# A change to a kernel

A Trainium2 kernel in raw Bass. Each change is traced through the code before it is run; then its result is given, and at the end why.

## The inputs

From the reference program:

~~~python
D_MODEL = 1024
BATCH = 1
SEQ = 1024
DEPTH = 1
DEC_BATCH = 8
DEC_SEQ = 1
PAST_LEN = 2048
PAGE_SIZE = 128
HEAD_DIM = 64
A_HEADS = 8
KV_HEADS = 2
GROUP = A_HEADS // KV_HEADS
CMP_STRIDE = 16
CMP_LEN = 2 * CMP_STRIDE
SEL_BLOCK = 64
N_SELECT = 16
WINDOW = 512
Q_BLOCK = 128
ATTN_SCALE = HEAD_DIM ** -0.5
B_HEADS = 8
B_DK = 128
B_DV = 64
HGRN_CHUNK = 32
D_FF = 4 * D_MODEL
DEEPNORM_ALPHA = (2.0 * DEPTH) ** 0.25
DEEPNORM_BETA = (8.0 * DEPTH) ** -0.25
LN_EPS = 1e-5
NEG = -1e30
FORCE = 1e6
Q_A = A_HEADS * HEAD_DIM
KV_A = 2 * KV_HEADS * HEAD_DIM
GATE_A = 3 * A_HEADS
Q_B = B_HEADS * B_DK
F_B = B_HEADS * B_DK
I_B = B_HEADS * B_DV
G_B = B_HEADS * B_DV
MERGE = 2 * D_MODEL
SPLITS = (Q_A, KV_A, KV_A, KV_A, GATE_A, Q_B, F_B, I_B, G_B, MERGE)
D_IN = Q_A + 3 * KV_A + GATE_A + Q_B + F_B + I_B + G_B + MERGE
kernel_name = 'nsa_hgrn2_deepnorm_hybrid_step'
~~~

The reference program's inputs, by name, type and shape:

~~~text
x_prompt: float32 [1, 1024, 1024]
x_sample: float32 [8, 1, 1024]
cache_cmp_kv: float32 [1, 160, 128, 2, 2, 64]
cache_sel_kv: float32 [1, 160, 128, 2, 2, 64]
cache_win_kv: float32 [1, 8, 512, 2, 2, 64]
state_hgrn: float32 [1, 8, 8, 128, 64]
page_table: int32 [8, 16]
w_in: float32 [1, 1024, 6424]
cmp_w: float32 [1, 2, 32, 64, 64]
cmp_pos: float32 [1, 2, 32, 64]
hgrn_lb_logits: float32 [2, 1024]
hgrn_norm_g: float32 [1, 64]
w_br_a: float32 [1, 512, 1024]
w_br_b: float32 [1, 512, 1024]
w_out: float32 [1, 1024, 1024]
ln1_g: float32 [1, 1024]
ln1_b: float32 [1, 1024]
w_up: float32 [1, 1024, 4096]
w_down: float32 [1, 4096, 1024]
ln2_g: float32 [1, 1024]
ln2_b: float32 [1, 1024]
~~~

## The kernel

This version passes the check below. Parts that the changes do not touch are left out, as marked.

~~~python
from contextlib import ExitStack
import numpy as np
import concourse.bass as bass
from concourse import mybir
F32 = mybir.dt.float32
F32R = mybir.dt.float32r
BF16 = mybir.dt.bfloat16
I32 = mybir.dt.int32
U32 = mybir.dt.uint32
ALU = mybir.AluOpType
ACT = mybir.ActivationFunctionType
AX = mybir.AxisListType
P = 128
D = 1024
KD = D // P
SEQ = 1024
NQ = SEQ // P
NB = 8
T = SEQ + NB
HD = 64
GROUPS = 2
PAGES = 16
PAST = 2048
STRIDE = 16
NCMP_P = SEQ // STRIDE
NCMP_S = PAST // STRIDE
CMP_LEN = 32
WINDOW = 512
SEL_BLOCK = 64
N_SELECT = 16
NBLK_S = PAST // SEL_BLOCK + 1
HG = 8
DV = 64
CH = 32
NCH = SEQ // CH
F_FF = 4096
NEG = -1e30
FORCE = 1e6
LN_EPS = 1e-5
ALPHA = 2.0 ** 0.25
NROW = NB * 8
C_QA, C_GLA, C_QB = 0, 1280, 1304
C_FB, C_IB, C_GB, C_MG = C_QB + 1024, C_QB + 2048, C_QB + 2560, C_QB + 3072
CONSTS = {}
def constants():
    parts = {}
    def put(name, a):
        full = np.zeros((P, int(np.prod(a.shape[1:]))), np.float32)
        full[:a.shape[0]] = a.reshape(a.shape[0], -1)
        parts[name] = full
# ... lines 51 to 79 left out
def positions():
    end = STRIDE * np.arange(NCMP_P) + CMP_LEN - 1
    return np.concatenate([np.arange(SEQ), end, end]).astype(np.float32)[None, :]
def block_order():
    b = np.arange(NBLK_S)
    return np.ascontiguousarray(np.broadcast_to(b[None, None, :] < b[None, :, None], (16, NBLK_S, NBLK_S)), np.float32)
def decode_biases():
    slope = 2.0 ** -(np.arange(NROW) % 8 + 1.0)
    l, c = np.arange(STRIDE), np.arange(NCMP_S)
    sel = slope[:, None, None] * (STRIDE * c[None, None, :] + l[None, :, None] - PAST)
    wpos = PAST - WINDOW + 4 * np.arange(P)[None, None, :] + np.arange(4)[None, :, None]
    win = np.where(PAST - wpos < WINDOW, slope[:, None, None] * (wpos - PAST), NEG)
    cmp = np.where(c < NCMP_S - 1, slope[:, None] * (STRIDE * c + CMP_LEN - 1 - PAST), NEG)
    zero = np.zeros((NROW, 1))
    return np.concatenate([sel.reshape(NROW, -1), zero, win.reshape(NROW, -1), zero, cmp], axis=1).astype(np.float32)
class Steps:
    def __init__(self, eng, sem):
        self.eng, self.sem, self.n = eng, sem, 0
    def __call__(self, ins):
        ins.then_inc(self.sem, 1)
        self.n += 1
        self.eng.wait_ge(self.sem, self.n)
def hybrid_step(nc, x_p, x_s, c_cmp, c_sel, c_win, state, table, w_in, cmp_w, cmp_pos, lb_logits, norm_g,
                w_br_a, w_br_b, w_out, ln1_g, ln1_b, w_up, w_down, ln2_g, ln2_b, consts, kpos, dbias, before_d,
                y_p, y_s_out, cmp_p, sel_p, win_p, hg_p, cmp_s, sel_s, win_s, hg_s):
    with ExitStack() as ctx:
        def sb(name, shape, dt=F32):
            return ctx.enter_context(nc.sbuf_tensor(name, shape, dt))
        def sem(name):
            return ctx.enter_context(nc.semaphore(name))
        NC_ = consts.shape[1]
        K = sb("consts_sb", [P, NC_])
        def const(name, rows=P):
            at, n = CONSTS[name]
            return K[0:rows, at:at + n]
# ... lines 115 to 117 left out
        def mask(name, i=0, n=P):
            at = CONSTS[name][0] + i * n
            return masks[:, at:at + n]
# ... lines 121 to 124 left out
        WR = 4
        wring_at = (nc.sbuf_base + 31) // 32 * 32
        wring = sb("wring", [P, WR, KD, P])
        ARENA = 32200
        arena_at = (nc.sbuf_base + 31) // 32 * 32
        arena = sb("arena", [P, ARENA])
        PS = ctx.enter_context(nc.psum_tensor("PS", [P, 8, 512], F32))
        def rounded(name, base, at, *dims):
            assert base + 4 * (at + int(np.prod(dims))) <= arena_at + 4 * ARENA
            return nc.alloc_sbuf_tensor_at(name, [P, *dims], F32R, offset=base + 4 * at)
        def view(at, *dims, rows=P):
            n = int(np.prod(dims))
            assert at + n <= ARENA, (at, n)
            v = arena[0:rows, at:at + n]
            names = "abcd"[:len(dims)]
            if len(dims) > 1:
                v = v.rearrange(f"p ({' '.join(names)}) -> p {' '.join(names)}",
                                **{names[i]: dims[i] for i in range(1, len(dims))})
            return v
        o = 0
        gates = view(o, NQ + 1, 24); o += (NQ + 1) * 24
        cw2 = view(o, 2, 8, P); o += 2 * 8 * P
        cpos = view(o, 2, 16); o += 32
        cb = view(o, 2, rows=HD); o += 2
        small = view(o, 64); o += 64
        kvd = view(o, 768, rows=NB); o += 768
        qbd = view(o, NB, NROW); o += NB * NROW
# ... lines 152 to 162 left out
        PT = [view(o, 2, 512)]
# ... lines 164 to 168 left out
        o_q1 = o; o += SEQ
        pr = view(o, 2, SEQ); o += 2 * SEQ
        o_kvtok = o_kept + 10 * T
        xhA = rounded("x_high_att", arena_at, o_kvtok, KD, T)
        xl = rounded("x_low", xT_at, 0, KD, T)
        whA = rounded("w_high_att", arena_at, o_kvtok + KD * T, 2, KD, P)
        wl = rounded("w_low", wring_at, 0, WR, KD, P)
        k1 = rounded("k_high_twice", arena_at, o_k, 2, 2, SEQ)
        k2 = [[rounded(f"k_low{br}{g}", arena_at, o_kept + tile * T, SEQ) for g, tile in enumerate(tiles)]
              for br, tiles in enumerate(((7, 6), (9, 8)))]
        kc1 = rounded("kc_high_twice", arena_at, o_kc, 2, NCMP_P)
        kc2 = rounded("kc_low", arena_at, o, 2, NCMP_P)
        q1 = [rounded("q_high_low0", arena_at, o_q, SEQ), rounded("q_high_low1", arena_at, o_q1, SEQ)]
        q2 = [rounded("q_high0", arena_at, o_q + SEQ, SEQ), rounded("q_high1", arena_at, o_kept + 4 * T, SEQ)]
        ph = sem("phase_done")
        c_in, mk_act = sem("consts_loaded"), sem("masks_ready")
        x_in = [sem(f"x_in{i}") for i in range(3)]
        xt_ps, xt_act, xt_dve = sem("xt_turned"), sem("xt_copied_act"), sem("xt_copied_dve")
        w_in_s = [sem(f"w_loaded{i}") for i in range(WR)]
        u_ps, u_act = sem("unit_chunk_ready"), sem("unit_chunk_copied")
        wh_act, wl_dve = sem("weight_high_parts"), sem("weight_low_parts")
        x_dve, x_pool = sem("x_whole_again_dve"), sem("x_whole_again_pool")
        kt_ps, kt_dve = sem("kv_turned"), sem("kv_copied")
        kv_out, shift_out = sem("kv_stored"), sem("window_shifted")
        cw_in = sem("cmp_weights_loaded")
        cp_ps, cp_act, cp_dve = sem("cmp_parts_ready"), sem("cmp_copied_act"), sem("cmp_steps_dve")
        kc_act, kc_dve = sem("compressed_k_high"), sem("compressed_k_low")
        ka_act, ka_dve, ka_pool, pos_in = sem("k_high_staged"), sem("k_low_staged"), sem("positions_staged"), sem("positions_loaded")
        q_s, ss_ps, e_act, m_dve, p_dve, q_row = (sem("q_staged"), sem("scores_ready"), sem("exp_done"), sem("max_done"),
                                      sem("probs_scaled"), sem("slope_row_set"))
        dch = sem("dve_steps")
        t_ps, t_act, t_dve, pv_ps, o_act = (sem("probs_turned"), sem("probs_copied_act"), sem("probs_copied_dve"),
                                            sem("pv_groups_done"), sem("attn_out_copied"))
        def toks(t):
            return P if t < NQ else NB
        wv = w_in[0].rearrange("(k p) c -> p k c", p=P)
        wv = (wv[:, 0:4], wv[:, 4:8])
        units = [(wv, C_QA + P * i, P, hA[:, i, :], ACT.Copy) for i in range(10)]
        units += [(wv, C_GLA, 24, hG, ACT.Sigmoid)]
        NU_ATT = len(units)
        CHUNKS = [(T // 3 * i, T // 3) for i in range(3)]
        def unit_out(x, m, cn):
            return PS[0:m, x % 5, 0:cn]
        NJ = 16 * NQ
        NOUT = 4 * NQ
        def job(j):
            pair, i, wc, two = j // 32, j // 4 % NQ, j // 2 % 2, j % 2
            return 2 * pair + two, i, wc
        def blocks(j):
            h, i, wc = job(j)
            if not wc:
                return [(0, P * b, P, P * b) for b in range(i + 1)]
            lo = max(0, i - 4)
            return [(1, P * b, P, P * (b - lo)) for b in range(lo, i + 1)] + [(2, 0, NCMP_P, 640)]
        def groups(j):
            bl = blocks(j)
            return [bl[:4]] + ([bl[4:]] if len(bl) > 4 else [])
        first_group = [0]
        second_groups = [0]
        for j in range(NJ):
            first_group.append(first_group[-1] + len(groups(j)))
            second_groups.append(second_groups[-1] + len(groups(j)) - 1)
        def evacuations(gr):
            full = sum(n == P for _, _, n, _ in gr)
            return [(P, 0, P * full)] * (full > 0) + [(NCMP_P, P * full, P * (full + 1))] * (full < len(gr))
        def exps(j):
            return 6 * (j // 4) + (1, 2, 4, 6)[j % 4]
        NSEL, NWIN = PAST + 1, WINDOW + 1
# ... lines 237 to 264 left out
        before = view(o, NBLK_S, NBLK_S, rows=16)
# ... lines 266 to 270 left out
        def xt_of(n, c, par, g):
            return xt2[HD * par:HD * (par + 1), n % 2, 1024 * c:1024 * (c + 1)].rearrange(
                "p (q g n) -> p q g n", q=4, g=2)[:, :, g, :]
# ... lines 274 to 311 left out
        U_IB, U_H = NU_ATT, NU_ATT + 8
# ... lines 313 to 322 left out
        BY_ACT = (0, 1, 4, 5, 6, 7)
        def wstep(h, s):
            return 20 * (h // 2) + 9 * (h % 2) + s
        wsteps = [(h, s) for h in range(HG) for s in range(11 if h % 2 else 9)]
        for i, (h, s) in enumerate(wsteps):
            assert wstep(h, s) == i
        def copied(i):
            mine = wsteps[i][1] in BY_ACT
            return (w_act if mine else w_dve), sum((s in BY_ACT) == mine for _, s in wsteps[:i + 1])
        xr = view(0, 2, D)
        mT = view(4 * T, KD, T)
# ... lines 334 to 356 left out
        NG = F_FF // (2 * P)
        U_M = len(units)
# ... lines 359 to 362 left out
        U_U = len(units)
# ... lines 364 to 367 left out
        NM = 3 * KD
# ... lines 369 to 382 left out
        def unit_done(n):
            if n < U_M:
                return u_ps, 3 * (n + 1)
            if n < U_U:
                i, part = (n - U_M) // 3, (n - U_M) % 3
                return g_ps, 4 * (3 * i + 2) + (1, 2, 4)[part]
            return u_ps, 3 * (n + 1 - (U_U - U_M))
        SPLITS_M, SPLITS_U = NU_ATT, NU_ATT + 2 * KD
        block = ctx.enter_context(nc.Block())
        @block.sync
        def _(sp):
            def load_unit(n):
                v, c, m, _, _ = units[n]
                if n >= WR:
                    sp.wait_ge(*unit_done(n - WR))
                for half in range(2):
                    sp.dma_start(wring[:, n % WR, 4 * half:4 * half + 4, 0:m], v[half][:, :, c:c + m]
                                 ).then_inc(w_in_s[n % WR], 16)
            sp.dma_start(K[:, :], consts).then_inc(c_in, 16)
            sp.dma_start(posrow, kpos).then_inc(pos_in, 16)
            for t in range(NQ + 1):
                if t >= 3:
                    sp.wait_ge(xt_ps, 2 * (t - 2))
                src = x_p[0, P * t:P * (t + 1), :] if t < NQ else x_s[:, 0, :]
                sp.dma_start(xs[0:toks(t), t % 3, :], src).then_inc(x_in[t % 3], 16)
                if t < WR:
# ... lines 409 to 446 left out
            for b in range(NB):
                n = 32 + b
                if b < 2:
                    sp.wait_ge(v_s, 15 + b)
                    sp.wait_ge(d_ps, 2 * 16 * 2 + 2 * (15 + b))
                else:
                    sp.wait_ge(d_ps, 96 + b - 1)
                sp.dma_start(raw[:, b % 2, 0:1024].rearrange("p (l c) -> p l c", l=4),
# ... lines 455 to 489 left out
            for t in range(NQ + 1):
                if t >= 2:
                    sp.wait_ge(f_dve, t - 1)
                src = x_p[0, P * t:P * (t + 1), :] if t < NQ else x_s[:, 0, :]
                sp.dma_start(xr[0:toks(t), t % 2, :], src).then_inc(xr_in[t % 2], 16)
            for g in range(NG):
# ... lines 496 to 508 left out
            for t in range(NQ + 1):
                sp.wait_ge(y_s, t + 1)
                dst = y_p[0, P * t:P * (t + 1), :] if t < NQ else y_s_out[:, 0, :]
                sp.dma_start(dst, x1[0:toks(t), t, :]).then_inc(y_out, 16)
            sp.wait_ge(y_out, 16 * (NQ + 1))
        def split_product(pe, out, wh, wlow, xh, xlow):
            tiles = len(wh)
            for k in range(tiles):
                for i, (w, x) in enumerate(((wh[k], xh[k]), (wh[k], xlow[k]), (wlow[k], xh[k]))):
                    mm = pe.matmul(out, w, x, start=(k == 0 and i == 0), stop=(k == tiles - 1 and i == 2))
            return mm
        def split_high(act, n, dst):
            m = units[n][2]
            act.wait_ge(w_in_s[n % WR], 32 * (n // WR + 1))
            act.activation(dst[:, :, 0:m], wring[:, n % WR, :, 0:m], ACT.Copy).then_inc(wh_act, 1)
        def split_low(dve, n, q, high):
            m = units[n][2]
            dve.wait_ge(wh_act, q + 1)
            dve.tensor_tensor(wl[:, n % WR, :, 0:m], wring[:, n % WR, :, 0:m], high[:, :, 0:m].bitcast(F32), ALU.subtract
                              ).then_inc(wl_dve, 1)
        def unit_matmuls(pe, n):
            v, c, m, _, _ = units[n]
            pe.wait_ge(w_in_s[n % WR], 32 * (n // WR + 1))
            for ci, (c0, cn) in enumerate(CHUNKS):
# ... lines 533 to 535 left out
                if n < NU_ATT:
                    mm = split_product(pe, unit_out(x, m, cn), [whA[:, n % 2, k, 0:m] for k in range(KD)],
                                       [wl[:, n % WR, k, 0:m] for k in range(KD)],
                                       [xhA[:, k, c0:c0 + cn] for k in range(KD)],
                                       [xl[:, k, c0:c0 + cn] for k in range(KD)])
                else:
                    for k in range(KD):
                        mm = pe.matmul(unit_out(x, m, cn), wring[:, n % WR, k, 0:m], xT[:, k, c0:c0 + cn],
# ... lines 544 to 546 left out
        def _(pe):
# ... lines 548 to 593 left out
            def scores(j):
                h, i, wc = job(j)
                if j % 16 == 0:
                    pe.wait_ge(q_s, 4 * (j // 16 + 1))
                    pe.wait_ge(q_row, 4 * (j // 16 + 1))
                if j % 64 == 0:
                    pe.wait_ge(ka_act, 2 * (h // 4 + 1))
                    pe.wait_ge(ka_dve, 4 * (h // 4 + 1))
                    pe.wait_ge(ka_pool, (2, 5)[h // 4])
                if j == 0:
                    pe.wait_ge(mk_act, 1)
                if j == 2:
                    pe.wait_ge(kc_act, 1)
                    pe.wait_ge(kc_dve, 2)
                    pe.wait_ge(ka_pool, 3)
                if j >= 2:
                    pe.wait_ge(e_act, exps(j - 2))
                qa, qb = q1[h % 2][:, P * i:P * (i + 1)], q2[h % 2][0:65, P * i:P * (i + 1)]
                g = h // 4
                if not wc:
                    spans = [(0, g, k0, min(512, P * (i + 1) - k0), k0) for k0 in range(0, P * (i + 1), 512)]
                else:
                    lo, n = P * max(0, i - 4), P * min(i + 1, 5)
                    spans = [(1, g, lo + k0, min(512, n - k0), k0) for k0 in range(0, n, 512)]
                n = spans[-1][3] + spans[-1][4]
                adds = [(n - P, mask("causal"))] + ([(0, mask("winlow"))] if wc and i >= 4 else [])
                for br, g, k0, n, col in spans:
                    out = PS[:, 2 * (j % 2) + col // 512, col % 512:col % 512 + n]
                    pe.matmul(out, qa, k1[:, br, g, k0:k0 + n], start=True, stop=False)
                    mine = [(c, m) for c, m in adds if col <= c < col + n]
                    mm = pe.matmul(out, qb, k2[br][g][0:65, k0:k0 + n], start=False, stop=True)
                    for c, m in mine:
                        mm = pe.matmul(PS[:, 2 * (j % 2) + c // 512, c % 512:c % 512 + P], mask("ident"), m, start=False,
                                       stop=True, skip_group_check=True)
                if wc:
                    pe.matmul(PS[:, 2 * (j % 2) + 1, 128:128 + NCMP_P], qa, kc1[:, g, :], start=True, stop=False)
                    mm = pe.matmul(PS[:, 2 * (j % 2) + 1, 128:128 + NCMP_P], qb, kc2[0:65, g, :], start=False, stop=True)
                    mm = pe.matmul(PS[:, 2 * (j % 2) + 1, 128:128 + NCMP_P], mask("ident"), mask("cmpmask", i, NCMP_P), start=False, stop=True,
                                   skip_group_check=True)
                mm.then_inc(ss_ps, 1)
            def turn(j, gi):
                h, i, wc = job(j)
                if gi == 0:
                    pe.wait_ge(p_dve, j + 1)
                    if j >= 1:
                        pe.wait_ge(t_act, j)
                else:
                    if second_groups[j] >= 1:
                        pe.wait_ge(t_dve, second_groups[j])
                for b, (br, k0, n, col) in enumerate(groups(j)[gi]):
                    mm = pe.transpose(PS[0:n, 4 + gi, P * b:P * (b + 1)], pr[:, j % 2, col:col + n], ident)
                mm.then_inc(t_ps, 1)
            def pv(n):
                h, i, wc = job(2 * n)
                g, j1 = h // 4, 2 * n + 1
                pe.wait_ge(t_act, j1 + 1)
                pe.wait_ge(t_dve, second_groups[j1 + 1])
                if wc == 0 and n >= 4:
                    pe.wait_ge(o_act, n // 2 - 1)
                bl = blocks(2 * n)
                for b, (br, k0, r, col) in enumerate(bl):
                    if br == 2:
                        v = vcN[:, g, :]
                    else:
                        at = 384 + 256 * br + HD * g
                        v = kvtok[:, k0 // P, at:at + HD]
                    for two in range(2):
                        mm = pe.matmul(PS[HD * two:HD * (two + 1), 6 + i % 2, 0:P], v[0:r, :],
                                       PT[(2 * n + two) % 3][0:r, b // 4, P * (b % 4):P * (b % 4 + 1)],
                                       start=(wc == 0 and b == 0), stop=(wc == 1 and b == len(bl) - 1),
                                       skip_group_check=True)
                mm.then_inc(pv_ps, 1)
            scores(0)
            scores(1)
            for j in range(NJ + 1):
                if j + 2 < NJ:
                    scores(j + 2)
                if j < NJ:
                    for gi in range(len(groups(j))):
                        turn(j, gi)
# ... lines 674 to 678 left out
            pe.matmul(PS[:, 7, 0:NB], const("pagespread", PAGES), tabf, start=True, stop=True).then_inc(pe_r, 1)
            pe.matmul(PS[0:NROW, 6, 0:24], const("ownT", NB), gates[0:NB, NQ, :], start=True, stop=True).then_inc(pe_r, 1)
            def cmp_turn(n):
                pe.wait_ge(raw_in[n % 2], 16 * (n // 2 + 1))
                for a, (c, par, q) in enumerate((c, par, q) for c in range(2) for par in range(2) for q in range(4)):
                    if a % 4 == 0 and n >= 1:
                        pe.wait_ge((cx_act, cx_dve)[c], 4 * (n - 1) + 2 * (par + 1))
                    at = 256 * (2 * q + par) + P * c
                    mm = pe.transpose(PS[:, a // 4, P * (a % 4):P * (a % 4 + 1)], raw[:, n % 2, at:at + P], ident)
                    if a % 4 == 3:
                        mm.then_inc(d_ps, 1)
            def cmp_products(n):
                b, half = n // 2, n % 2
                pe.wait_ge(cx_act, 4 * (n + 1))
                pe.wait_ge(cx_dve, 4 * (n + 1))
                if half == 0 and b >= 2:
                    pe.wait_ge(vc_s, b - 1)
                for c in range(2):
                    for q in range(4):
                        mm = pe.matmul(PS[:, 4 + 2 * (b % 2) + c, 0:256], cw2[:, c, 4 * half + q, :],
                                       xt2[:, n % 2, 256 * (4 * c + q):256 * (4 * c + q + 1)],
                                       start=(half == 0 and q == 0), stop=(half == 1 and q == 3))
                mm.then_inc(dc_ps, 1)
# ... lines 702 to 721 left out
            def sel_turn(n):
                m = n - 16
                pe.wait_ge(raw_in[n % 2], 16 * (n // 2 + 1))
                for a in range(8):
                    if a % 4 == 0:
                        if m >= 1:
                            pe.wait_ge((d_act, d_dve)[a // 4], m)
                    mm = pe.transpose(PS[:, 4 + a // 4, P * (a % 4):P * (a % 4 + 1)],
                                      raw[:, n % 2, 256 * a:256 * a + P], ident)
                    if a % 4 == 3:
                        mm.then_inc(d_ps, 1)
            def sel_scores(m):
                b, half = m // 2, m % 2
                for s in range(2):
                    pe.wait_ge((d_act, d_dve)[s], m + 1)
                    pe.matmul(PS[0:NROW, 2 * half + s, :], qbd[:, b, :], ktd[:, s, :], start=(b == 0),
                              stop=(b == NB - 1)).then_inc(sc_ps, 1)
# ... lines 739 to 803 left out
            def wbank(h, s):
                i = wstep(h, s)
                if i >= 3:
                    pe.wait_ge(*copied(i - 3))
                return 5 + i % 3
            def turn_out(h):
                pe.wait_ge(on_s, h + 1)
                for s in (9, 10):
                    bank = wbank(h, s)
                    for j in range(4):
                        mm = pe.transpose(PS[:, bank, P * j:P * (j + 1)], onb[:, 4 * (s - 9) + j, :], ident)
                    mm.then_inc(w_ps, 1)
# ... lines 816 to 901 left out
            def turn_x1(t):
                n = toks(t)
                pe.wait_ge(x1_s, t + 1)
                for half in range(2):
                    if t >= 2:
                        pe.wait_ge(x1l_dve, 2 * (t - 2) + half + 1)
                    for j in range(4):
                        k = 4 * half + j
                        mm = pe.transpose(PS[:, 4 + 2 * (t % 2) + half, P * j:P * j + n], x1[0:n, t, P * k:P * (k + 1)],
                                          ident[0:n, 0:n])
                    mm.then_inc(xt1_ps, 1)
# ... lines 913 to 928 left out
            def up(i):
                n = U_U + i
                pe.wait_ge(wl_dve, SPLITS_U + i + 1)
                for ci, (c0, cn) in enumerate(CHUNKS):
                    x = 3 * i + ci
                    if x >= 5:
                        pe.wait_ge(relu_act, x - 4)
                    split_product(pe, unit_out(x, P, cn), [whM[:, i % 2, k] for k in range(KD)],
                                  [wl[:, n % WR, k] for k in range(KD)], [x1h[:, k, c0:c0 + cn] for k in range(KD)],
                                  [xl[:, k, c0:c0 + cn] for k in range(KD)]).then_inc(u_ps, 1)
# ... lines 939 to 958 left out
        def _(act):
# ... lines 960 to 970 left out
            def unit_copy(n):
                v, c, m, dst, fn = units[n]
                for ci, (c0, cn) in enumerate(CHUNKS):
                    act.wait_ge(u_ps, 3 * n + ci + 1)
                    act.activation(dst[0:m, c0:c0 + cn], unit_out(3 * n + ci, m, cn), fn).then_inc(u_act, 1)
# ... lines 976 to 980 left out
            def stage_q(n):
                cols = slice(512 * (n % 2), 512 * (n % 2 + 1))
                if n >= 2:
                    act.wait_ge(ss_ps, 16 * (n - 1))
                for two in range(2):
                    q = hA[HD * two:HD * (two + 1), n // 2, cols]
                    act.activation(q1[two][HD * two:HD * (two + 1), cols], q, ACT.Copy, scale=HD ** -0.5).then_inc(q_s, 1)
                    act.activation(q2[two][0:HD, cols], q, ACT.Copy, scale=HD ** -0.5).then_inc(q_s, 1)
            def stage_k(g):
                for br in range(2):
                    act.activation(k1[0:HD, br, g, :], hA[HD * g:HD * (g + 1), 6 + 2 * br, 0:SEQ], ACT.Copy
                                   ).then_inc(ka_act, 1)
            act.wait_ge(kt_ps, 2 * (NQ + 1))
            stage_k(0)
# ... lines 995 to 1001 left out
            def exp(j):
                h, i, wc = job(j)
                sc = PS[:, 2 * (j % 2):2 * (j % 2) + 2, :].rearrange("p a n -> p (a n)")
                act.wait_ge(m_dve, j + 1)
                if j >= 2:
                    act.wait_ge(t_ps, first_group[j - 1])
                if not wc:
                    n = P * (i + 1)
                    act.activation(pr[:, j % 2, 0:n], sc[:, 0:n], ACT.Exp,
                                   bias=small[:, 16 * (j % 4):16 * (j % 4) + 1],
                                   accum_out=small[:, 16 * (j % 4) + 4:16 * (j % 4) + 5]).then_inc(e_act, 1)
                else:
                    for w, (c0, n) in enumerate(((0, P * min(i + 1, 5)), (640, NCMP_P))):
                        act.activation(pr[:, j % 2, c0:c0 + n], sc[:, c0:c0 + n], ACT.Exp, bias=small[:, 16 * (j % 4) + w:16 * (j % 4) + w + 1],
                                       accum_out=small[:, 16 * (j % 4) + 4 + w:16 * (j % 4) + 5 + w]).then_inc(e_act, 1)
            def out(n):
                pair, i = n // NQ, n % NQ
                act.wait_ge(pv_ps, 2 * n + 2)
                act.activation(aT[:, pair, P * i:P * (i + 1)], PS[:, 6 + i % 2, 0:P], ACT.Copy).then_inc(o_act, 1)
# ... lines 1021 to 1026 left out
            for j in range(NJ):
# ... lines 1028 to 1031 left out
                for e, (r, c0, c1) in enumerate(ev):
                    ins = act.activation(PT[j % 3][0:r, 0, c0:c1], PS[0:r, 4, c0:c1], ACT.Copy)
                    if e == len(ev) - 1:
                        ins.then_inc(t_act, 1)
                if j + 2 < NJ:
                    exp(j + 2)
                if j % 4 == 2 and j >= 6:
# ... lines 1039 to 1046 left out
            def part1(b):
                act.wait_ge(dc_ps, 2 * b + 2)
                if b >= 1:
                    act.wait_ge(kv_d, b)
                act.activation(tmp1, PS[HD:P, 4 + 2 * (b % 2):6 + 2 * (b % 2), 0:256].rearrange(
                    "p c (g n) -> p c g n", g=2), ACT.Copy).then_inc(kv_a, 1)
# ... lines 1053 to 1076 left out
            for b in range(NB):
                act.wait_ge(d_ps, 96 + b + 1)
                act.wait_ge(sc_ps, (31, 32)[b] if b < 2 else 33 + b - 1)
                act.activation(ktd[:, b % 2, :], PS[:, 4 + b % 2, :], ACT.Copy).then_inc(d_act, 1)
            act.wait_ge(dve_r, 7)
# ... lines 1082 to 1094 left out
            def step_copy(h, s):
                i = wstep(h, s)
                act.wait_ge(w_ps, i + 1)
                dst = kkt[:, 4 * s:4 * s + 4, :] if s < 2 else Ub[:, 8 * (s - 4):8 * (s - 3), :]
                if s == 0 and h >= 1:
                    act.wait_ge(w_ps, wstep(h - 1, 7) + 1)
                if s == 4:
                    act.wait_ge(vt_ps, NQ + 1)
                    if h >= 1:
                        act.wait_ge(s_s, NCH * h)
                act.activation(dst, PS[:, 5 + i % 3, :].rearrange("p (a n) -> p a n", n=dst.shape[2]), ACT.Copy
                               ).then_inc(w_act, 1)
            ra = Steps(act, r_act)
            def decay(h):
                act.wait_ge(hf, h + 1)
                if h >= 1:
                    act.wait_ge(hk, h)
                act.activation(lfb, fT[:, h % 2, 0:SEQ], ACT.Ln).then_inc(hl, 1)
                act.wait_ge(hs, h + 1)
                act.activation(lfb, lcb, ACT.Exp, scale=-1.0).then_inc(he, 1)
                act.wait_ge(he, 2 * h + 1)
                act.activation(lcb, lcb, ACT.Exp).then_inc(he, 1)
# ... lines 1117 to 1157 left out
            def rstd_of(t):
                n = toks(t)
                act.wait_ge(ln_v, t + 1)
                ra2(act.activation(rstd[0:n, 0:1], mv[0:n, 1:2], ACT.Ln, bias=epsb[0:n, :]))
                ra2(act.activation(rstd[0:n, 1:2], rstd[0:n, 0:1], ACT.Exp, scale=-0.5))
# ... lines 1163 to 1199 left out
        def _(dve):
# ... lines 1201 to 1216 left out
            for t in range(NQ + 1):
                n = toks(t)
                dve.wait_ge(kt_ps, 2 * t + 1)
                kv = kvtok[:, t, :] if t < NQ else kvd
                dve.tensor_copy(kv[0:n, 0:512], PS[0:n, 4 + 2 * (t % 2), :]).then_inc(kt_dve, 1)
                dve.wait_ge(kt_ps, 2 * t + 2)
                dve.tensor_copy(kv[0:n, 512:768], PS[0:n, 5 + 2 * (t % 2), 0:256]).then_inc(kt_dve, 1)
                dve.tensor_copy(gates[0:n, t, :], PS[0:n, 5 + 2 * (t % 2), 256:280]).then_inc(kt_dve, 1)
            def low_k(g):
                for br in range(2):
                    k = hA[HD * g:HD * (g + 1), 6 + 2 * br, 0:SEQ]
                    dve.tensor_copy(k1[HD:P, br, g, :], k).then_inc(ka_dve, 1)
                    dve.wait_ge(ka_act, 2 * g + br + 1)
                    dve.wait_ge(ka_dve, 4 * g + 2 * br + 1)
                    dve.tensor_tensor(k2[br][g][0:HD, :], k, k1[HD * g:HD * (g + 1), br, g, :].bitcast(F32), ALU.subtract
                                      ).then_inc(ka_dve, 1)
            def slope_row(n):
                cols = slice(512 * (n % 2), 512 * (n % 2 + 1))
                if n >= 2:
                    dve.wait_ge(ss_ps, 16 * (n - 1))
                for two in range(2):
                    dve.tensor_scalar(q2[two][64:65, cols], const("fresh")[64:65, cols], 0.0, 2.0 ** -(2 * (n // 2) + two + 1),
                                      ALU.mult, ALU.add).then_inc(q_row, 1)
                    dve.wait_ge(q_s, 4 * n + 2 * two + 1)
                    at, to = slice(HD * two, HD * (two + 1)), slice(HD * (1 - two), HD * (2 - two))
                    dve.scalar_tensor_tensor(out=q1[two][to, cols], in0=hA[at, n // 2, cols], scalar=HD ** -0.5,
                                             in1=q1[two][at, cols].bitcast(F32), op0=ALU.mult, op1=ALU.subtract
                                             ).then_inc(q_row, 1)
            dve.wait_ge(kt_ps, 2 * (NQ + 1))
            low_k(0)
# ... lines 1247 to 1263 left out
            slope_row(0)
            slope_row(1)
            steps = Steps(dve, dch)
            def mark(ins):
                ins.then_inc(dch, 1)
                steps.n += 1
            def maxima(j):
                h, i, wc = job(j)
                dve.wait_ge(ss_ps, j + 1)
                sc = PS[:, 2 * (j % 2):2 * (j % 2) + 2, :].rearrange("p a n -> p (a n)")
                nm = small[:, 16 * (j % 4):16 * (j % 4) + 4]
                n = P * (i + 1) if not wc else P * min(i + 1, 5)
                if wc:
                    ins = dve.tensor_reduce(nm[:, 1:2], sc[:, 640:704], AX.X, ALU.max, negate=True)
                    if i == 0:
                        steps(ins)
                        steps(dve.tensor_scalar(nm[:, 1:2], nm[:, 1:2], 1e29, None, ALU.min))
                    else:
                        mark(ins)
                dve.tensor_reduce(nm[:, 0:1], sc[:, 0:n], AX.X, ALU.max, negate=True).then_inc(m_dve, 1)
            def scale(j):
                h, i, wc = job(j)
                dve.wait_ge(e_act, exps(j))
                sm = small[:, 16 * (j % 4):16 * (j % 4) + 16]
                w = 2 if wc else 1
                if wc and i == 0:
                    steps(dve.tensor_scalar(sm[:, 5:6], sm[:, 5:6], 1e-30, None, ALU.max))
                steps(dve.reciprocal(sm[:, 8:8 + w], sm[:, 4:4 + w]))
                gt = gates[:, i, 3 * h:3 * h + 3]
                if wc:
                    mark(dve.tensor_scalar(pr[:, j % 2, 640:704], pr[:, j % 2, 640:704], sm[:, 9:10], gt[:, 0:1], ALU.mult, ALU.mult))
                n = P * (i + 1) if not wc else P * min(i + 1, 5)
                dve.tensor_scalar(pr[:, j % 2, 0:n], pr[:, j % 2, 0:n], sm[:, 8:9], gt[:, 1 + wc:2 + wc], ALU.mult, ALU.mult
                                  ).then_inc(p_dve, 1)
            def second(j):
                if len(groups(j)) < 2:
                    return
                dve.wait_ge(t_ps, first_group[j] + 2)
                if j >= 3:
                    dve.wait_ge(pv_ps, (j - 3) // 2 + 1)
                ev = evacuations(groups(j)[1])
                for e, (r, c0, c1) in enumerate(ev):
                    ins = dve.tensor_copy(PT[j % 3][0:r, 1, c0:c1], PS[0:r, 5, c0:c1])
                    if e == len(ev) - 1:
                        ins.then_inc(t_dve, 1)
            maxima(0)
            maxima(1)
            scale(0)
            for j in range(NJ):
                if j + 2 < NJ:
                    maxima(j + 2)
                if j + 1 < NJ:
                    scale(j + 1)
                second(j)
                if j == 2:
                    low_k(1)
                if j % 16 == 4 and 1 <= j // 16 < 7:
                    slope_row(j // 16 + 1)
            ds = Steps(dve, dst2)
            ds(dve.memset(qbd[:, :, :], 0.0))
            qf = qbd.rearrange("p b r -> p (b r)")
# ... lines 1325 to 1346 left out
            def blocks_of(b):
                dve.wait_ge(kv_a, b + 1)
                if b >= 2:
                    dve.wait_ge(vc_ps, b - 1)
                for c in range(2):
                    for g in range(2):
                        dst = kcd[:, b, :] if c == 0 else vct[:, b % 2, :]
                        ins = dve.scalar_tensor_tensor(
                            out=dst[HD * g:HD * (g + 1), 0:NCMP_S - 1],
                            in0=PS[0:HD, 4 + 2 * (b % 2) + c, NCMP_S * g:NCMP_S * (g + 1) - 1],
                            scalar=cb[0:HD, c:c + 1], in1=tmp1[:, c, g, 1:NCMP_S], op0=ALU.add, op1=ALU.add)
                ins.then_inc(kv_d, 1)
            def cmp_v(b):
                dve.wait_ge(vc_ps, b + 1)
                dve.tensor_copy(vcd[:, b, :], PS[:, 4 + 2 * (b % 2), 256:384]).then_inc(vc_s, 1)
# ... lines 1362 to 1380 left out
            ds(dve.tensor_scalar(dsm[:, 6:7], dsm[:, 3:4], 1e-30, None, ALU.max))
            ds(dve.reciprocal(dsm[:, 7:8], dsm[:, 6:7]))
            rs(dve.tensor_scalar(P_cmp, P_cmp, dsm[:, 7:8], None, ALU.mult))
            dve.wait_ge(pe_r, 4)
# ... lines 1385 to 1416 left out
            dve.wait_ge(act_r, 3)
            ds(dve.reciprocal(dsm[:, 8:10], dsm[:, 4:6]))
            ds(dve.tensor_tensor(dsm[:, 10:12], dsm[:, 8:10], grow[:, 1:3], ALU.mult))
            ds(dve.tensor_scalar(P_sel, P_sel, dsm[:, 10:11], None, ALU.mult))
# ... lines 1421 to 1448 left out
            hv(dve.tensor_tensor(lbt[:, 5, :], lbt[:, 3, :], lbt[:, 4, :], ALU.add))
            hv(dve.reciprocal(lbt[:, 2, :], lbt[:, 5, :]))
            hv(dve.tensor_tensor(lbt[:, 0, :], lbt[:, 3, :], lbt[:, 2, :], ALU.mult))
            hv(dve.tensor_scalar(lbt[:, 1, :], lbt[:, 0, :], -1.0, 1.0, ALU.mult, ALU.add))
# ... lines 1453 to 1455 left out
            for t in range(NQ + 1):
                n = toks(t)
                dve.wait_ge(vt_ps, t + 1)
                dve.tensor_copy(vt[:, t, :] if t < NQ else vdec, PS[0:n, 5 + t % 3, :]).then_inc(vt_dve, 1)
            maskb = const("hgmask").bitcast(U32)
            def turned_out(h):
                for s in (9, 10):
                    i = wstep(h, s)
                    dve.wait_ge(w_ps, i + 1)
                    c0 = 512 * (s - 9)
                    dve.scalar_tensor_tensor(out=rT[:, h // 2, c0:c0 + 512], in0=PS[:, 5 + i % 3, :], scalar=ngt[:, 0:1],
                                             in1=gbs[:, h // 2, c0:c0 + 512], op0=ALU.mult, op1=ALU.mult
                                             ).then_inc(w_dve, 1)
# ... lines 1469 to 1491 left out
            for h in range(HG):
# ... lines 1493 to 1500 left out
                for c in range(NCH):
# ... lines 1502 to 1505 left out
                    if c == 0:
                        ins = dve.tensor_copy(Sb[:, 0, :], Ub[:, 0, :])
                    else:
                        ins = dve.scalar_tensor_tensor(out=Sb[:, c, :], in0=Sb[:, c - 1, :], scalar=dec[:, c:c + 1],
                                                       in1=Ub[:, c, :], op0=ALU.mult, op1=ALU.add)
# ... lines 1511 to 1554 left out
            def x_low(k):
                dve.wait_ge(xh_act, k + 1)
                dve.tensor_tensor(xl[:, k, :], xT[:, k, :], xhM[:, k, :].bitcast(F32), ALU.subtract).then_inc(xl_dve, 1)
# ... lines 1558 to 1576 left out
            def norm(t, done):
                n = toks(t)
                y = x1[0:n, t, :]
                lc(dve.bn_stats(stats[0:n, 0, :], y[:, 0:512]))
                lc(dve.bn_stats(stats[0:n, 1, :], y[:, 512:D]))
                dve.bn_aggr(mv[0:n, :], stats[0:n, :, :]).then_inc(ln_v, 1)
                dve.wait_ge(ln_r, 2 * (t + 1))
                lc(dve.tensor_scalar(y, y, mv[0:n, 0:1], rstd[0:n, 1:2], ALU.subtract, ALU.mult))
                lc(dve.tensor_tensor(y, y, lng[0:n, 0, :], ALU.mult))
                dve.tensor_tensor(y, y, lng[0:n, 1, :], ALU.add).then_inc(done, 1)
            def x1_low(t):
                for half in range(2):
                    dve.wait_ge(xt1_act, 2 * t + half + 1)
                    at = (slice(None), slice(4 * half, 4 * half + 4), slice(P * t, P * t + toks(t)))
                    dve.tensor_tensor(xl[at], PS[:, 4 + 2 * (t % 2) + half, :].rearrange("p (j n) -> p j n", j=4)[:, :, 0:toks(t)],
                                      x1h[at].bitcast(F32), ALU.subtract).then_inc(x1l_dve, 1)
# ... lines 1593 to 1613 left out
            def square(i):
                u = uT[(i // 2) % 2][:, i % 2, 0, :]
                dve.wait_ge(relu_act, 3 * (i + 1))
                dve.tensor_tensor(u, u, u, ALU.mult).then_inc(sq_dve, 1)
            def hidden_low(i):
                g = i // 2
                dve.wait_ge(uh_act, i + 1)
                dve.tensor_tensor(uR[g % 2][:, i % 2, 0, :], uT[g % 2][:, i % 2, 0, :],
                                  uR[g % 2][:, i % 2, 1, :].bitcast(F32), ALU.subtract).then_inc(ul_dve, 1)
            def weights_low(i):
                if i < F_FF // P:
                    split_low(dve, U_U + i, SPLITS_U + i, whM[:, i % 2])
            def moments(t):
                n = toks(t)
                for half in range(2):
                    lc(dve.bn_stats(stats2[0:n, t, half, :], x1[0:n, t, 512 * half:512 * (half + 1)]))
                lc(dve.bn_aggr(mv2[0:n, t, 0:2], stats2[0:n, t, :, :]))
                dve.tensor_scalar(mv2[0:n, t, 2:3], mv2[0:n, t, 0:1], -1.0, None, ALU.mult).then_inc(l2_v, 1)
            def shift(t):
                dve.wait_ge(l2_g, t + 1)
                y = x1[0:toks(t), t, :]
                dve.tensor_tensor(y, y, lng[0:toks(t), 1, :], ALU.add).then_inc(y_s, 1)
            for g in range(NG + 1):
# ... lines 1637 to 1641 left out
                if g == 0:
                    hidden_low(1)
                    weights_low(3)
                else:
                    for t in range(NQ + 1):
                        if g < NG and t == 1:
# ... lines 1648 to 1653 left out
                            dve.wait_ge(dn_ps, d + 1)
                            if g > 1:
                                dve.wait_ge(dn_dve, d - 17)
                            y = x1[0:n, t, 512 * half:512 * (half + 1)]
                            dve.tensor_tensor(y, y, PS[0:n, 5 + d % 3, :], ALU.add).then_inc(dn_dve, 1)
                        if g == NG:
                            dve.wait_ge(dn_dve, d + 1)
                            moments(t)
                            if t >= 2:
                                shift(t - 2)
                if g < NG:
                    dve.wait_ge(wdh_act, g + 1)
                    dve.tensor_tensor(wdl[:, g % 2], wdn[:, g % 2], wdh[:, :, :].bitcast(F32), ALU.subtract
                                      ).then_inc(wdl_dve, 1)
            shift(NQ - 1)
            shift(NQ)
        @block.gpsimd
        def _(pool):
            pool.wait_ge(u_ps, 3 * NU_ATT)
            pool.wait_ge(xt_dve, 2 * (NQ + 1))
            for k in range(5, KD):
                pool.tensor_tensor(xT[:, k, :], xl[:, k, :].bitcast(F32), xhA[:, k, :].bitcast(F32), ALU.add).then_inc(x_pool, 1)
            pool.wait_ge(pos_in, 16)
            pool.wait_ge(kt_ps, 2 * (NQ + 1))
            for br in range(2):
                pool.tensor_copy(k2[br][0][64:65, :], posrow[:, 0:SEQ]).then_inc(ka_pool, 1)
            pool.tensor_copy(kc2[64:65, :, :], posrow[:, SEQ:].rearrange("a (g n) -> a g n", g=2)).then_inc(ka_pool, 1)
            pool.wait_ge(ka_act, 4)
            pool.wait_ge(ka_dve, 8)
            pool.wait_ge(ka_pool, 2)
            for br in range(2):
                pool.tensor_copy(k2[br][1][64:65, :], k2[br][0][64:65, :].bitcast(F32)).then_inc(ka_pool, 1)
            pool.wait_ge(ix_s, 2)
            for n in range(32):
                src = (c_cmp if n < 16 else c_sel)[0].rearrange("n (r l) c g d -> (n r) (l c g d)", l=8)
                b, half = (n % 16) // 2, n % 2
                if n >= 2:
                    pool.wait_ge(d_ps, 4 * (n - 1) if n <= 17 else 64 + 2 * (n - 17))
                if n >= 18:
                    pool.wait_ge(v_s, n - 17)
                pool.indirect_dma_start(out=raw[:, n % 2, :], out_offset=None, in_=src,
                                        in_offset=bass.IndirectOffsetOnAxis(ap=idx[:, half, b:b + 1], axis=0)
                                        ).then_inc(raw_in[n % 2], 16)
            pool.wait_ge(ph, 6)
            pool.memset(vbd, 0.0).then_inc(zd, 1)
            pool.wait_ge(zd, 1)
            pool.wait_ge(vt_dve, NQ + 1)
            for h in range(HG + 1):
                if h < HG:
                    if h >= 1:
                        pool.wait_ge(w_ps, wstep(h - 1, 7) + 1)
                    for j in range(4):
                        pool.tensor_copy(vbd[CH * j:CH * (j + 1), :, j, :],
                                         vt[CH * j:CH * (j + 1), :, DV * h:DV * (h + 1)]).then_inc(vb_s, 1)
                if h >= 1:
                    pool.wait_ge(s_s, NCH * h)
                    pool.dma_start(hg_p[0, 0, h - 1], Sb[:, NCH - 1, :]).then_inc(hg_out, 16)
            pool.wait_ge(ln2_in, 32)
            for t in range(NQ + 1):
                pool.wait_ge(l2_n, t + 1)
                y = x1[0:toks(t), t, :]
                pool.tensor_tensor(y, y, lng[0:toks(t), 0, :], ALU.mult).then_inc(l2_g, 1)
_INS = ['x_prompt', 'x_sample', 'cache_cmp_kv', 'cache_sel_kv', 'cache_win_kv', 'state_hgrn', 'page_table', 'w_in',
        'cmp_w', 'cmp_pos', 'hgrn_lb_logits', 'hgrn_norm_g', 'w_br_a', 'w_br_b', 'w_out', 'ln1_g', 'ln1_b', 'w_up',
        'w_down', 'ln2_g', 'ln2_b']
_KV = (2, GROUPS, HD)
_OUTS = [(1, SEQ, D), (NB, 1, D), (1, 1, SEQ) + _KV, (1, 1, SEQ) + _KV, (1, 1, WINDOW) + _KV, (1, 1, HG, P, DV),
         (1, NB, 1) + _KV, (1, NB, 1) + _KV, (1, NB, WINDOW) + _KV, (1, NB, HG, P, DV)]
def kernel(**inputs):
# ... lines 1723 to 1729 left out
    for name, a in given.items():
        arrays[f"in_{name}"] = a
        args.append(nc.dram_tensor(f"in_{name}", a.shape, mybir.dt.from_np(a.dtype), kind="ExternalInput").ap())
    for i, shape in enumerate(_OUTS):
        args.append(nc.dram_tensor(f"out_{i}", shape, F32, kind="ExternalOutput").ap())
# ... lines 1735 to 1738 left out
~~~

## The check

Each version is built for the chip and then run in the instruction-level simulator with its race detector on. The run must end, and the outputs must be finite and agree with the reference within bounds. A version can fail by a data race, a semaphore race, a deadlock, NaN or inf, wrong values, a read of memory that it has not written, or a refusal by the build. The simulator fills memory that was never written with NaN and refuses most reads of bytes that still belong to an earlier tile.

## Change 1, to the kernel above

~~~diff
--- before.py
+++ after.py
@@ -194,9 +194,10 @@
         cp_ps, cp_act, cp_dve = sem("cmp_parts_ready"), sem("cmp_copied_act"), sem("cmp_steps_dve")
         kc_act, kc_dve = sem("compressed_k_high"), sem("compressed_k_low")
         ka_act, ka_dve, ka_pool, pos_in = sem("k_high_staged"), sem("k_low_staged"), sem("positions_staged"), sem("positions_loaded")
-        q_s, ss_ps, e_act, m_dve, p_dve, q_row = (sem("q_staged"), sem("scores_ready"), sem("exp_done"), sem("max_done"),
+        q_s, ss_ps, e_act, m_dve, p_pool, q_row = (sem("q_staged"), sem("scores_ready"), sem("exp_done"), sem("max_done"),
                                       sem("probs_scaled"), sem("slope_row_set"))
-        dch = sem("dve_steps")
+        dch, rc_dve = sem("dve_steps"), sem("row_sums_inverted")
+        pc_pool = sem("cmp_probs_scaled")
         t_ps, t_act, t_dve, pv_ps, o_act = (sem("probs_turned"), sem("probs_copied_act"), sem("probs_copied_dve"),
                                             sem("pv_groups_done"), sem("attn_out_copied"))
         def toks(t):
@@ -634,7 +635,9 @@
             def turn(j, gi):
                 h, i, wc = job(j)
                 if gi == 0:
-                    pe.wait_ge(p_dve, j + 1)
+                    pe.wait_ge(p_pool, j + 1)
+                    if wc:
+                        pe.wait_ge(pc_pool, j // 4 * 2 + j % 2 + 1)
                     if j >= 1:
                         pe.wait_ge(t_act, j)
                 else:
@@ -1288,13 +1291,7 @@
                 w = 2 if wc else 1
                 if wc and i == 0:
                     steps(dve.tensor_scalar(sm[:, 5:6], sm[:, 5:6], 1e-30, None, ALU.max))
-                steps(dve.reciprocal(sm[:, 8:8 + w], sm[:, 4:4 + w]))
-                gt = gates[:, i, 3 * h:3 * h + 3]
-                if wc:
-                    mark(dve.tensor_scalar(pr[:, j % 2, 640:704], pr[:, j % 2, 640:704], sm[:, 9:10], gt[:, 0:1], ALU.mult, ALU.mult))
-                n = P * (i + 1) if not wc else P * min(i + 1, 5)
-                dve.tensor_scalar(pr[:, j % 2, 0:n], pr[:, j % 2, 0:n], sm[:, 8:9], gt[:, 1 + wc:2 + wc], ALU.mult, ALU.mult
-                                  ).then_inc(p_dve, 1)
+                dve.reciprocal(sm[:, 8:8 + w], sm[:, 4:4 + w]).then_inc(rc_dve, 1)
             def second(j):
                 if len(groups(j)) < 2:
                     return
@@ -1683,6 +1680,17 @@
             pool.wait_ge(ka_pool, 2)
             for br in range(2):
                 pool.tensor_copy(k2[br][1][64:65, :], k2[br][0][64:65, :].bitcast(F32)).then_inc(ka_pool, 1)
+            for j in range(NJ):
+                h, i, wc = job(j)
+                sm = small[:, 16 * (j % 4):16 * (j % 4) + 16]
+                gt = gates[:, i, 3 * h:3 * h + 3]
+                pool.wait_ge(rc_dve, j + 1)
+                if wc:
+                    pool.tensor_scalar(pr[:, j % 2, 640:704], pr[:, j % 2, 640:704], sm[:, 9:10], gt[:, 0:1], ALU.mult, ALU.mult
+                                       ).then_inc(pc_pool, 1)
+                n = P * (i + 1) if not wc else P * min(i + 1, 5)
+                pool.tensor_scalar(pr[:, j % 2, 0:n], pr[:, j % 2, 0:n], sm[:, 8:9], gt[:, 1 + wc:2 + wc], ALU.mult, ALU.mult
+                                   ).then_inc(p_pool, 1)
             pool.wait_ge(ix_s, 2)
             for n in range(32):
                 src = (c_cmp if n < 16 else c_sel)[0].rearrange("n (r l) c g d -> (n r) (l c g d)", l=8)
~~~

### Trace

1. The hunks in order.
   - Semaphores: `p_dve` becomes `p_pool`. `rc_dve` ("row_sums_inverted") and `pc_pool` ("cmp_probs_scaled") are new. `dch` stays.
   - `turn(j, 0)` on PE now waits `p_pool >= j + 1`, and for `wc` jobs also `pc_pool >= j // 4 * 2 + j % 2 + 1`.
   - `scale(j)` on DVE loses `steps(...)` around the reciprocal and both `tensor_scalar` instructions on `pr`. The reciprocal into `small` now increments `rc_dve`.
   - Pool gains a loop over `NJ` = 128 jobs that scales `pr` (columns 640:704 and 0:n), reading `small` and `gates`. It stands after the `k2[br][1][64:65, :]` copies and before `pool.wait_ge(ix_s, 2)`.

2. Counts of the new semaphores.
   - `rc_dve` gets one increment per `scale(j)`, so j + 1 after job j. Pool waits `rc_dve >= j + 1`, which agrees.
   - `p_pool` gets one per Pool trip, matching PE's `j + 1`.
   - `pc_pool` grows only on `wc` jobs. `wc = j // 2 % 2`, so j = 2, 3, 6, 7 and so on. For j = 2 the wait is 0 + 0 + 1 = 1; for j = 3 it is 2; for j = 6 it is 2 + 0 + 1 = 3; for j = 127 it is 62 + 1 + 1 = 64. There are 64 `wc` jobs, so the last value exists and no count is short.

3. Legality of the new Pool instructions. The operands are `pr`, `small` and `gates`, all `view(...)` slices of the SBUF `arena`. The Trainium skill's PSUM page states that GpSimd cannot access PSUM, and no PSUM operand appears here. Both pointer scalars, `sm[:, 9:10]` and `gt[:, 0:1]`, are F32 and have 128 rows. No unsupported memory is involved.

4. Data ordering between DVE and Pool.
   - The reciprocal writes `sm[:, 8:8 + w]` and its completion increments `rc_dve`, for which Pool waits before reading.
   - `scale(j)` had already waited `e_act >= exps(j)`, so the Exp writes of `pr[:, j % 2]` precede the increment. Pool's read of `pr` is ordered through it.
   - `gates` is written by DVE with `kt_dve` increments. Did Pool see those writes complete? `gates[0:n, t, :]` is written before `low_k(0)` on the same queue. Part of that region (lines 1247 to 1263) is left out, and this ordering is left open here. It is secondary to the next question.

5. When can Pool reach its first scaling? The lines ahead of the new loop are:
   `pool.wait_ge(ka_act, 4)`, `pool.wait_ge(ka_dve, 8)`, `pool.wait_ge(ka_pool, 2)`.
   `low_k(g)` makes two increments of `ka_dve` per `br`, four per call. `low_k(0)` gives 4, and the value 8 needs `low_k(1)`. PE agrees with this reading: it waits `ka_dve >= 4 * (h // 4 + 1)`, so 4 for the first half of the heads and 8 for the second.
   `low_k(1)` sits in the DVE main loop under `if j == 2:`, after `maxima(4)`, `scale(3)` and `second(2)`.

6. Question: can DVE reach `low_k(1)` without any Pool scaling? PE by hand:
   - `scores(0)` and `scores(1)` run, giving `ss_ps` = 2. Their waits need `ka_dve >= 4` and `ka_pool >= 2`, which Pool gives before its blocking waits.
   - Loop j = 0: `scores(2)` waits `e_act >= exps(0)` = 1, `kc_act`, `kc_dve` and `ka_pool >= 3`. Pool's first three copies (two `k2[br][0]`, one `kc2`) give 3. It runs, and `ss_ps` = 3.
   - Then `turn(0, 0)` waits `p_pool >= 1`. Only Pool's new loop increments `p_pool`.
   - `scores(3)` is issued at j = 1, behind `turn(0, 0)` in PE's program.

7. DVE by hand over the same span:
   - `maxima(0)` and `maxima(1)` need `ss_ps` 1 and 2. `scale(0)` needs `e_act >= 1` and gives `rc_dve` = 1.
   - Loop j = 0: `maxima(2)` needs `ss_ps >= 3`, met. `scale(1)` needs `e_act >= exps(1)` = 2 and gives `rc_dve` = 2. `second(0)` returns, since `blocks(0)` has one entry and so one group. Neither `if` fires.
   - Loop j = 1: `maxima(3)` waits `ss_ps >= 4`. That needs `scores(3)`, which stands behind `turn(0, 0)`.
   - Loop j = 2 with `low_k(1)` comes only after this wait, so `ka_dve` stays at 4.

8. The ring is therefore closed: Pool waits `ka_dve >= 8`, which DVE gives only past `maxima(3)`; `maxima(3)` waits `ss_ps >= 4`, which PE gives only past `turn(0, 0)`; `turn(0, 0)` waits `p_pool >= 1`, which Pool gives only past `ka_dve >= 8`.
   Could a hidden line supply the missing increments? The left-out DVE lines 1247 to 1263 lie between `low_k(0)` and `slope_row(0)`. If they raised `ka_dve`, PE's thresholds of 4 and 8 and the `4 * g + 2 * br + 1` wait inside `low_k` would no longer mean what they count. The printed pair of calls already totals exactly 8. An extra supplier is not consistent with the printed arithmetic.

9. In the version before the change the same Pool wait was harmless. `p_dve` came from DVE's own `scale(j)`: `scale(0)` released `turn(0, 0)`, PE issued `scores(3)` and `scores(4)`, and DVE reached `low_k(1)` while Pool merely idled. The removed DVE instructions carried the increment that kept PE moving; its replacement stands behind a wait on later DVE work.

10. Remaining places, briefly.
   - Reuse of `pr[:, j % 2]`: `exp(j)` waits `t_ps >= first_group[j - 1]`, meaning that the turns of job j - 2 are done. Those follow `p_pool` and `pc_pool`, so Exp does not overwrite ahead of Pool.
   - Reuse of `small` slot j % 4: job j + 4's maxima needs `ss_ps >= j + 5`, and `scores(j + 4)` is issued after `turn(j + 1)`, which waits for Pool's job j + 1. PE has by then also waited `p_pool >= j + 1`, so Pool's reads of job j are done.
   - A second stall of the same kind later on is moot.

11. Weighing. The `gates` ordering that step 4 leaves open could matter only after Pool's first scaling. The ring of step 8 comes before that scaling, on every schedule, because each engine takes its waits in program order. The forecast is a hang in the attention phase, with PE at `turn(0, 0)`, DVE at `maxima(3)` and Pool at `ka_dve >= 8`.

Verdict before the run: it deadlocks (chance of passing: 2 in 100).

### Result

The version deadlocked.

~~~text
DeadlockException: Deadlock detected!
simulate(): machine quiescent with 29 timeline(s) still parked — deadlock:
  core 0 I-13082: parked on SemWait { wait: SyncWait { sync_type: semaphore, id: 142, ant_name: Some("probs_turned"), wait_mode: sem_ge_imm, wait_value: Some(1), wait_reg: None }, receive_overhead_ns: 8 }
  core 0 I-15575: parked on SemWait { wait: SyncWait { sync_type: semaphore, id: 134, ant_name: Some("scores_ready"), wait_mode: sem_ge_imm, wait_value: Some(4), wait_reg: None }, receive_overhead_ns: 7 }
  core 0 I-159: parked on SemWait { wait: SyncWait { sync_type: semaphore, id: 100, ant_name: Some("phase_done"), wait_mode: sem_ge_imm, wait_value: Some(3), wait_reg: None }, receive_overhead_ns: 0 }
[cut]
~~~

## Trying a fix

Step 8 found the ring. The message's `scores_ready` wait for 4 is its `maxima(3)`; `probs_turned` waiting for 1 shows that `turn(0, 0)` never finished. Both follow from Pool's stop at `ka_dve` 8. `phase_done` 3 is probably a later-phase waiter; the message is cut before Pool's entry.

~~~diff
--- before.py
+++ after.py
@@ -1676,9 +1676,4 @@
                 pool.tensor_copy(k2[br][0][64:65, :], posrow[:, 0:SEQ]).then_inc(ka_pool, 1)
             pool.tensor_copy(kc2[64:65, :, :], posrow[:, SEQ:].rearrange("a (g n) -> a g n", g=2)).then_inc(ka_pool, 1)
-            pool.wait_ge(ka_act, 4)
-            pool.wait_ge(ka_dve, 8)
-            pool.wait_ge(ka_pool, 2)
-            for br in range(2):
-                pool.tensor_copy(k2[br][1][64:65, :], k2[br][0][64:65, :].bitcast(F32)).then_inc(ka_pool, 1)
             for j in range(NJ):
                 h, i, wc = job(j)
@@ -1692,4 +1687,10 @@
                 pool.tensor_scalar(pr[:, j % 2, 0:n], pr[:, j % 2, 0:n], sm[:, 8:9], gt[:, 1 + wc:2 + wc], ALU.mult, ALU.mult
                                    ).then_inc(p_pool, 1)
+                if j == 4:
+                    pool.wait_ge(ka_act, 4)
+                    pool.wait_ge(ka_dve, 8)
+                    pool.wait_ge(ka_pool, 2)
+                    for br in range(2):
+                        pool.tensor_copy(k2[br][1][64:65, :], k2[br][0][64:65, :].bitcast(F32)).then_inc(ka_pool, 1)
             pool.wait_ge(ix_s, 2)
             for n in range(32):
~~~

Pool scales jobs 0 to 4 first. `scale(4)` follows `low_k(1)` on DVE, so `rc_dve` 5 already implies `ka_dve` 8 and `ka_act` 4. The copies raise `ka_pool` to 5 long before `scores(64)`, which follows `turn(61)`. The main remaining risk is the order of the `gates` writes before Pool's reads, now carried by `rc_dve`; the original relied on DVE order in the same manner. Unseen later reuse of the arena is a smaller risk. Chance of passing: 85 in 100.

The patched version failed with a data race.

~~~text
RaceCondition: Serialization hazard (Pool instruction with Q7 core 0 reading SBUF partitions 64-79 then Pool instruction with Q7 core 4 reading SBUF partitions 64-79): the earlier instruction is Pool instruction #11 and engine Pool is only synchronized with Pool instructions through #10 when the current instruction issues; two Q7 cores both reading, or both writing, the same 16 SBUF partitions at the same time can corrupt data and hang the Pool engine (seen on trn2 hardware). Make the Pool engine wait for the earlier instruction's completion before it issues the current one.
Earlier instruction:
I-19450 :  PL TensorCopy out=[dt.float32r@kc_low_59_set+8192:[[128, 1], [1, 128]]] in=[dt.float32@arena_set+2086304:[[32200, 1], [1, 128]]]  update:S[positions_staged]++1
Current instruction:
[cut]
~~~

### A second try, on top of the first

The ring is gone; the run reaches a fault that it hid, which the first patch also laid out twice more. Earlier is the third `ka_pool` copy, into `kc2` (`kc_low`) from partition 64: its core 0 reads 64-79. The current instruction is cut, likely job 0's scaling, which starts at partition 0, so its core 4 reads 64-79. The loop's `rc_dve` wait reaches back through `scores(0)` only to `ka_pool` 2, leaving the third copy open; the change put these scalings behind it. Printed places with the same slip are job 4's scaling before the moved `k2[br][1]` copies, and those copies before job 5's scaling. Each change of start partition needs a completion wait: `ka_pool` 3 before the loop, `p_pool` 5 before the moved copies, `ka_pool` 5 after. The first also covers the old wait for 2.

~~~diff
--- before.py
+++ after.py
@@ -1676,4 +1676,5 @@
                 pool.tensor_copy(k2[br][0][64:65, :], posrow[:, 0:SEQ]).then_inc(ka_pool, 1)
             pool.tensor_copy(kc2[64:65, :, :], posrow[:, SEQ:].rearrange("a (g n) -> a g n", g=2)).then_inc(ka_pool, 1)
+            pool.wait_ge(ka_pool, 3)
             for j in range(NJ):
                 h, i, wc = job(j)
@@ -1690,7 +1691,8 @@
                     pool.wait_ge(ka_act, 4)
                     pool.wait_ge(ka_dve, 8)
-                    pool.wait_ge(ka_pool, 2)
+                    pool.wait_ge(p_pool, 5)
                     for br in range(2):
                         pool.tensor_copy(k2[br][1][64:65, :], k2[br][0][64:65, :].bitcast(F32)).then_inc(ka_pool, 1)
+                    pool.wait_ge(ka_pool, 5)
             pool.wait_ge(ix_s, 2)
             for n in range(32):
~~~

All three waits count only increments of Pool instructions already issued, so none can close a ring: three copies give 3, jobs 0 to 4 give `p_pool` 5, two more copies give `ka_pool` 5. All scalings start at partition 0 and keep one core mapping. Risks left are the `gates` order, which rests on DVE finishing in order before `rc_dve`, and a Pool instruction after the loop that starts elsewhere, though `ph` and `zd` waits stand there. Chance of passing: 86 in 100.

The patched version passed the check.

The run confirms that ring and core hazard are both gone in the patched version, which was not run on a chip; no run tested the `p_pool` 5 or later `ka_pool` 5 wait alone. It is a cure, giving up overlap between Q7 cores at three points. "Each change of start partition needs a completion wait" is false: `vbd` copies start at `CH * j` without one, on disjoint partitions.

## Why change 1 failed

Two rules decide the case. The first comes from the code: each engine meets its waits in program order, so a release that stands behind a wait on later work of the engines it releases closes a ring. Before the change DVE's own `scale(0)` raised `p_dve`, so Pool could idle at its waits.

The second comes from the chip: in a Pool compute instruction the Q7 cores are counted from the operand's start partition. Two instructions that start at different partitions can therefore put two cores on the same 16 partitions. Before the change no scaling with 128 partitions ran on Pool beside the one-row copies at partition 64.

A chip would hang in the ring too: the waits are the program's own, and the Trainium skill's page on debugging hangs names unsatisfiable semaphore waits as a usual cause.

The trace in hindsight. Step 8 decided the deadlock, joining step 5's count with the order traced in steps 6 and 7. Step 5 quotes `pool.wait_ge(ka_act, 4)`, which stands ahead of the wait for 8, but does not count it, and step 11 leaves it out: its last two increments come from `stage_k(1)`, whose call is not printed, so Pool may have stopped one wait earlier than forecast, and the first try's "Pool's stop at `ka_dve` 8" shares that gap. The ring holds either way.

Step 3 tested the new Pool instructions for memory and operands only. It did not compare their start partition with that of the copies at partition 64 ahead of them, which is where the second fault lay.

Step 8 argued over left-out DVE lines between `low_k(0)` and `slope_row(0)`; the printed counts, not the result, leave no hidden supplier of `ka_dve` likely.

Step 4 left open whether the `gates` writes are ordered before Pool's reads, with lines unseen. The patched version has the same reads and adds no wait on `kt_dve`, so the simulator reports no race there.

To carry over. When work that releases another engine moves to a different queue, list every wait that already stands ahead of it there, and check whether any of them needs a later step of the engines that the moved work releases. On Pool, also compare the start partitions of compute instructions that no completion wait or explicit drain separates: where two of them have different cores both reading, or both writing, the same 16 partitions, the later one needs a wait that covers the earlier one's completion, or an explicit drain before it.
